# Conformer-style block with latent attention, gated convolution and two feed-forward layers

A Trainium2 kernel in raw Bass, and a series of changes to it. Each change is traced through the code, then its result is given.

One block holds a program for each engine, and semaphores alone order them. Many values for the PE are cut into a `HI` and a `LO` part, and `PASSES` lists the three products that are summed. Attention takes the heads in pairs over `TURNS`, with `NU` units a turn: in a typical unit the PE forms row maxima, scores and the product with `vs`, the scalar engine forms exponentials, and the vector engine reduces, cuts operands and divides. During unit `m` the maxima of unit `m + 1` are prepared, and in every even unit but the last the next head is turned through bank `MISC` of `ps` into `qkT`. The convolution's taps, its layer norm and the cutting of the output weights are fitted between these steps.

## The inputs

The reference program's inputs, by name, type and shape:

~~~text
x: float32 [1, 1024, 1024]
c: float32 [1, 1024]
positions: int32 [1, 1024]
w_ada: float32 [1, 1024, 9216]
b_ada: float32 [1, 9216]
ffn1_wg: float32 [1, 1024, 2816]
ffn1_wu: float32 [1, 1024, 2816]
ffn1_wd: float32 [1, 2816, 1024]
w_in: float32 [1, 1024, 1440]
g_q_lat: float32 [1, 256]
g_kv_lat: float32 [1, 128]
w_q_up: float32 [1, 256, 768]
w_kv_up: float32 [1, 128, 1024]
g_q_head: float32 [1, 96]
g_k_head: float32 [1, 96]
conv_w: float32 [1, 31, 1, 512]
conv_b: float32 [1, 512]
g_conv_ln: float32 [1, 512]
b_conv_ln: float32 [1, 512]
w_out: float32 [1, 1024, 1024]
ffn2_wg: float32 [1, 1024, 2816]
ffn2_wu: float32 [1, 1024, 2816]
ffn2_wd: float32 [1, 2816, 1024]
g_final: float32 [1, 1024]
~~~

## The kernel

This version passes the check below. Parts that the changes do not touch are left out, as marked.

~~~python
from contextlib import ExitStack
import numpy as np
import concourse.bass as bass
from concourse import mybir
from concourse.alu_op_type import AluOpType as ALU
ACT = mybir.ActivationFunctionType
AX_X = mybir.AxisListType.X
F32 = mybir.dt.float32
F32R = mybir.dt.float32r
I32 = mybir.dt.int32
P = 128
HALF = 512
EPS = 1e-6
HI, LO = 0, 1
PASSES = ((HI, HI), (HI, LO), (LO, HI))
def build(nc, A, out):
    D = A["x"].shape[2]
    S = A["x"].shape[1]
    FF = A["ffn1_wg"].shape[2]
    KC = D // P
    NT = S // P
    NH = S // HALF
    THALF = NT // NH
    CPG = 2
    GROUPS = FF // (CPG * P)
    GW = CPG * P
    CH = A["conv_b"].shape[1]
    CONV_K = A["conv_w"].shape[1]
    QL, KVL = A["g_q_lat"].shape[1], A["g_kv_lat"].shape[1]
    QK = A["g_q_head"].shape[1]
    NHD = A["w_q_up"].shape[2] // QK
    VH = (D - CH) // NHD
    NOPE = A["w_kv_up"].shape[2] // NHD - VH
    ROPE = QK - NOPE
    W_IN_L = QL + KVL + ROPE
    N_MOD = A["w_ada"].shape[2] // D
# ... lines 37 to 45 left out
    CONV_PAD = CONV_K // 2
    INV_FREQ = [float(np.float32(1) / np.float32(np.float32(10000.0) ** np.float32(j / ROPE))) for j in range(0, ROPE, 2)]
    ROUND = 12582912.0
    TWO_PI = (6.28125, 0.0019354820251464844, 2 * np.pi - 6.28125 - 0.0019354820251464844)
    PI_IN = 3.1415925
    with ExitStack() as ctx:
        def sem(name):
            return ctx.enter_context(nc.semaphore(name))
        def region(size, *variants):
            made = []
            for v in variants:
                with ExitStack() as inner:
                    used = 0
                    for name, shape, dt in v:
                        used += int(np.prod(shape[1:])) * 4
                        made.append(inner.enter_context(nc.sbuf_tensor(name, shape, dt)))
                    assert used <= size, (v, used, size)
            ctx.enter_context(nc.sbuf_tensor(f"region_{made[0].name}", [P, size // 4], F32))
            return made
        def sb(name, shape, dt=F32):
            return ctx.enter_context(nc.sbuf_tensor(name, shape, dt))
        KB = 1024
        ident = sb("ident", [P, P])
        ones = sb("ones", [P, P])
        CC = CH // P
        V_BADA, V_C = 0, N_MOD * KC
        V_CB = V_C + KC
        V_LG, V_LB = V_CB + CC, V_CB + 2 * CC
        V_GQ, V_GKV = V_CB + 3 * CC, V_CB + 3 * CC + QL // P
        NV = V_GKV + KVL // P
# ... lines 76 to 83 left out
        NZ = W_IN_L // 2
        ACW = S + CONV_K + 1
# ... lines 86 to 97 left out
        X = (xh, xl)
# ... lines 99 to 104 left out
        EX = (E0, E1)
# ... lines 106 to 111 left out
        CZ = (czh, czl)
# ... lines 113 to 130 left out
        ps = ctx.enter_context(nc.psum_tensor("ps", [P, 8, HALF], F32))
        MISC = 7
# ... lines 133 to 149 left out
        h_dram = nc.dram_tensor("h_saved_rows", (P, NT, D), F32).ap()
# ... lines 151 to 155 left out
            def __init__(self, before, banks, first_slot=0):
                self.tiles, self.units = before * NT, before * NH * KC
                self.banks = banks
                self.first_slot = first_slot
            def slot(self, t):
                return (t + self.first_slot) % NT
        def gate_up_sems(n):
            g = Sems()
            g.g_in, g.u_in, g.gu_hi, g.gu_lo, g.gu_mm, g.silu, g.mul = (sem(f"{n}_{what}") for what in (
                "g_in", "u_in", "gu_hi", "gu_lo", "gu_mm", "silu", "mul"))
            return g
        def ffn_sems(n):
            g = gate_up_sems(n)
            g.d_in, g.d_scaled, g.d_hi, g.d_lo, g.a_hi, g.a_lo, g.down_mm, g.added = (sem(f"{n}_{what}") for what in (
                "d_in", "d_scaled", "d_hi", "d_lo", "a_hi", "a_lo", "down_mm", "added"))
            return g
        ns = [Norm(0, ((2, 3, 4, 5, 6), (4, 5, 6))), Norm(1, ((2, 3, 7), (4, 5, 6)), THALF), Norm(2, ((2, 3, 7), (4, 5, 6)))]
        FINAL = 3 * NT
        fs = [ffn_sems("ffn1"), ffn_sems("ffn2")]
        U = gate_up_sems("glu")
        h_saved, h_back = sem("h_saved"), [sem(f"h_back{n}") for n in range(2)]
        small_in, lat_in = sem("small_in"), [sem("lat_in0"), sem("lat_in1")]
        up_in = [sem("wq_in"), sem("wkv_in")]
        pads, pos_ok, trig_ok, cw_ok = sem("pads"), sem("pos_ok"), sem("trig_ok"), sem("cw_ok")
        wl_hi, wl_lo, lat_mm, z_sq, z_rstd = (sem(n) for n in (
            "wl_hi", "wl_lo", "lat_mm", "z_sq", "z_rstd"))
        z_turned, z_hi, z_lo = sem("z_turned"), sem("z_hi"), sem("z_lo")
        up_scaled, up_hi, up_lo, up_mm, up_out = (sem(n) for n in ("up_scaled", "up_hi", "up_lo", "up_mm", "up_out"))
        qk_sq, qk_sum_t, qk_sum, qk_rstd, rope = (sem(n) for n in ("qk_sq", "qk_sum_t", "qk_sum", "qk_rstd", "rope"))
        grot_in, dve_step, cs_ok, tap0, rot_step = sem("grot_in"), sem("dve_step"), sem("cs_ok"), sem("tap0"), sem("rot_step")
        conv = sem("conv")
        prod_ok, conv_add = sem("prod_ok"), sem("conv_add")
        slot_q, slot_k, k_ones = sem("slot_q"), sem("slot_k"), sem("k_ones")
        qk_turned, qk_y, qk_hi, qk_lo = sem("qk_turned"), sem("qk_y"), sem("qk_hi"), sem("qk_lo")
        max_mm, s_max, m_row, m_hi, m_lo = (sem(n) for n in ("max_mm", "s_max", "m_row", "m_hi", "m_lo"))
        s_mm, s_exp, pv_mm, pv_rec, pv_out = (sem(n) for n in ("s_mm", "s_exp", "pv_mm", "pv_rec", "pv_out"))
        v_ok, pv_copied = sem("v_ok"), sem("pv_copied")
        ln_mean, ln_mm, ln_act, ln_pool, ln_dve = (sem(n) for n in ("ln_mean", "ln_mm", "ln_act", "ln_pool", "ln_dve"))
        wo_in, wo_scaled, wo_hi, wo_lo = [sem("wo_in0"), sem("wo_in1")], sem("wo_scaled"), sem("wo_hi"), sem("wo_lo")
        mix_hi, mix_lo, mix_mm, mix_added = sem("mix_hi"), sem("mix_lo"), sem("mix_mm"), sem("mix_added")
        gfin_in, o_ok = sem("gfin_in"), sem("o_ok")
        def sp_load_gu(e, f, w, g):
            if not (isinstance(g, int) and g == 0):
                e.wait_ge(f.gu_lo, g * (2 * CPG))
            e.dma_start(rawg[:], w[0][:, :, bass.ds(g * GW, GW)]).then_inc(f.g_in, 16)
            e.dma_start(rawu[:], w[1][:, :, bass.ds(g * GW, GW)]).then_inc(f.u_in, 16)
        def sp_load_d(e, f, w, g):
            if not (isinstance(g, int) and g == 0):
                e.wait_ge(f.d_lo, g * CPG)
            e.dma_start(rawd[:], w[2][:, bass.ds(g * CPG, CPG), :]).then_inc(f.d_in, 16)
        def act_hi_gu(e, f, g, c, gate_free, ms=(0, 1), arrived=None):
            for m in ms:
                raw = (rawg, rawu)[m]
                e.wait_ge((arrived or (f.g_in, f.u_in))[m], g * 16 + 16)
                if m == 0 and gate_free is not None:
                    e.wait_ge(f.gu_mm, gate_free)
                e.activation(W1[:, c, m, HI], raw[:, :, c * P:(c + 1) * P], ACT.Copy).then_inc(f.gu_hi, 1)
        def dve_lo_gu(e, f, g, c, m):
            raw = (rawg, rawu)[m]
            e.wait_ge(f.gu_hi, g * (2 * CPG) + (2 * c + m + 1))
            e.tensor_tensor(W1[:, c, m, LO], raw[:, :, c * P:(c + 1) * P], W1[:, c, m, HI].bitcast(F32),
                            ALU.subtract).then_inc(f.gu_lo, 1)
        def dve_scale_d(e, f, g):
            e.wait_ge(f.d_in, g * 16 + 16)
            for c in range(CPG):
                e.scalar_tensor_tensor(out=rawd[:, c], in0=rawd[:, c], scalar=0.5, in1=grow[:], op0=ALU.mult,
                                       op1=ALU.mult).then_inc(f.d_scaled, 1)
        def act_hi_d(e, f, g, wd=WD):
            for c in range(CPG):
                e.wait_ge(f.d_scaled, g * CPG + c + 1)
                e.activation(wd[:, c, HI], rawd[:, c], ACT.Copy).then_inc(f.d_hi, 1)
        def dve_lo_d(e, f, g, wd=WD, cs=range(CPG)):
            for c in cs:
                e.wait_ge(f.d_hi, g * CPG + c + 1)
                e.tensor_tensor(wd[:, c, LO], rawd[:, c], wd[:, c, HI].bitcast(F32), ALU.subtract).then_inc(f.d_lo, 1)
        STEPS = [(0, 0), (0, 1), (1, 0), (1, 1)]
        FIRST_STEPS = [(0, 0), (1, 0), (0, 1), (1, 1)]
        def pe_gateup(e, f, n, g, first=False, after={}, ahead=KC):
            for s, (c, h) in enumerate(FIRST_STEPS if first else STEPS):
                if not (first and s < 2):
# ... lines 236 to 255 left out
        def act_silu(e, f, n, g, s):
# ... lines 257 to 259 left out
            else:
                e.wait_ge(x_lo, n.units + NH * KC)
            e.activation(tmp[:, s % 2], ps[:, 2 * (s % 2)], ACT.Silu).then_inc(f.silu, 1)
        def dve_hidden(e, f, g, par, s, steps=STEPS):
            c, h = steps[s]
            tok = slice(h * HALF, (h + 1) * HALF)
            e.wait_ge(f.silu, g * 4 + s + 1)
            e.tensor_tensor(tmp[:, s % 2], ps[:, 2 * (s % 2) + 1], tmp[:, s % 2], ALU.mult).then_inc(f.mul, 1)
            e.wait_ge(f.mul, g * 4 + s + 1)
            e.tensor_copy(AT[:, par, c, HI, tok], tmp[:, s % 2]).then_inc(f.a_hi, 1)
            e.wait_ge(f.a_hi, g * 4 + s + 1)
            e.tensor_tensor(AT[:, par, c, LO, tok], tmp[:, s % 2], AT[:, par, c, HI, tok].bitcast(F32),
                            ALU.subtract).then_inc(f.a_lo, 1)
        DB = 3
        def pe_down(e, f, g, par, ks, wd=WD):
# ... lines 275 to 290 left out
        def dve_add(e, f, g, ks):
            for k in ks:
                t, h = divmod(k, 2)
                e.wait_ge(f.down_mm, g * (2 * NT) + k + 1)
                dst = H[:, t, h * HALF:(h + 1) * HALF]
                e.tensor_tensor(dst, ps[:, 4 + k % DB], dst, ALU.add).then_inc(f.added, 1)
        def act_square(e, n, t):
            aside = t >= THALF and n.tiles > 0
            if aside and t > THALF:
                e.wait_ge(sumsq, n.tiles + t)
            e.activation(grow[:] if aside else XS[:, n.slot(t)], H[:, t], ACT.Square, accum_out=stat[:, t:t + 1])\
                .then_inc(sumsq, 1)
        def act_scale_row(e, n, t):
            e.wait_ge(rms_inv, n.tiles + t + 1)
            e.activation(XS[:, n.slot(t)], H[:, t], ACT.Copy, scale=stat[:, 2 * NT + t:2 * NT + t + 1]).then_inc(scaled, 1)
        def act_norm(e, n, shift, scale, ready, before_unit, before_rows):
            for t in range(THALF):
                ready(t)
# ... lines 309 to 331 left out
        def pe_turn_unit(e, n, u):
# ... lines 333 to 341 left out
            mm.then_inc(turned, 1)
        def act_modulate(e, n, shift, scale, u):
            h, kc = divmod(u, KC)
            e.wait_ge(turned, n.units + u + 1)
            if u >= 2:
                e.wait_ge(x_lo, n.units + u - 1)
            e.activation(tmp[:, u % 2], ps[:, n.banks[h][kc % len(n.banks[h])]], ACT.Identity,
                         bias=modc[:, shift * KC + kc:shift * KC + kc + 1],
                         scale=modc[:, scale * KC + kc:scale * KC + kc + 1]).then_inc(modulated, 1)
        def dve_cut_x(e, n, units):
            for u in units:
                h, kc = divmod(u, KC)
                tok = slice(h * HALF, (h + 1) * HALF)
                e.wait_ge(modulated, n.units + u + 1)
                e.tensor_copy(xh[:, kc, tok], tmp[:, u % 2]).then_inc(x_hi, 1)
                e.wait_ge(x_hi, n.units + u + 1)
                e.tensor_tensor(xl[:, kc, tok], tmp[:, u % 2], xh[:, kc, tok].bitcast(F32), ALU.subtract)\
                    .then_inc(x_lo, 1)
        def sp_ada_piece(e, v, kc):
            j = (v - 2) * KC + kc
            if not (isinstance(v, int) and v == 2 and kc < 2):
                e.wait_ge(ada_step, v * KC + kc - 1)
            e.dma_start(ada_raw[:, kc % 2], ada_d[:, kc, bass.ds(v * D, D)]).then_inc(ada_in[kc % 2], 16)
# ... lines 365 to 403 left out
        def dve_ada_half(e, v, h):
# ... lines 405 to 408 left out
            e.wait_ge(col_half, v * 2 + (h - 3))
            e.tensor_reduce(modc[:, bass.ds(v * KC + h * (KC // 2), KC // 2)], part, AX_X, ALU.add).then_inc(col_sum, 1)
            if h == 1:
                e.wait_ge(col_sum, v * 2 - 4)
                cols = bass.ds(v * KC, KC)
                e.tensor_tensor(modc[:, cols], modc[:, cols], vect[:, cols], ALU.add).then_inc(mod_ok, 1)
        def dve_gate1_row(e, h):
            e.wait_ge(acc_used, 2 * G1 + h - 1)
            half = grow[:, h * HALF:(h + 1) * HALF]
            e.tensor_tensor(half, ps[:, MISC], half, ALU.add).then_inc(col_half, 1)
        def dve_row_diag(e, v, row=grow):
            e.tensor_tensor(row[:].rearrange("p (k j) -> p k j", k=KC), ident[:].unsqueeze(1).broadcast_to([P, KC, P]),
                            modc[:, v * KC:(v + 1) * KC].unsqueeze(2).broadcast_to([P, KC, P]), ALU.mult).then_inc(row_src, 1)
        ROW_BANKS = (MISC, 4)
        def pe_row(e, r, row=grow):
            e.wait_ge(row_src, r + 1)
            for h in range(2):
                mm = e.matmul(ps[:, ROW_BANKS[h]], ones[:], row[:, h * HALF:(h + 1) * HALF], start=True, stop=True)
            mm.then_inc(row_mm, 1)
        def dve_row_copy(e, r, row=grow):
            e.wait_ge(row_mm, r + 1)
            for h in range(2):
                e.tensor_copy(row[:, h * HALF:(h + 1) * HALF], ps[:, ROW_BANKS[h]]).then_inc(row_ok, 1)
        LAST = (GROUPS - 1) // 2 - 1
        def run_turns(e, turn):
            turn(0, False)
            with e.Fori(1, LAST) as i:
                turn(i, False)
            turn(LAST, True)
        def ada_pieces(i, j):
            if isinstance(i, int) and i == 0:
                return [((SHM, SMX)[j - 1], kc) for kc in range(KC)]
            return [(i + SMX, kc) for kc in range(KC // 2 * (j - 1), KC // 2 * j)]
# ... lines 442 to 468 left out
            def turn(i, last):
                period(i * 2 + 1, False, False)
                period(i * 2 + 2, False, last)
            run_turns(e, turn)
        def dve_period(e, f, g, par, last, pieces, made):
            def some(k):
                for v, kc in pieces[len(pieces) * k // 4:len(pieces) * (k + 1) // 4]:
                    dve_ada_piece(e, v, kc)
# ... lines 477 to 526 left out
        def vector_made(i, j):
            if isinstance(i, int) and i == 0:
                return (SHM, SMX)[j - 1]
            return i + SMX if j == 2 else None
        def dve_turns(e, f, ada):
            def turn(i, last):
                for j, par in ((1, 1), (2, 0)):
                    dve_period(e, f, i * 2 + j, par, last and j == 2, ada_pieces(i, j) if ada else [],
                               vector_made(i, j) if ada else None)
            run_turns(e, turn)
# ... lines 537 to 548 left out
        NU = 2 * NH
        TURNS = NHD // 2
        AUG = QK + 1
        def at(i, m):
            return (i + m // NU, m % NU)
        def pe_max(e, i, m, p, start=False):
# ... lines 555 to 557 left out
            if p == 0:
                e.wait_ge(qk_lo, i * 8 + (hp * 4 + 3 + h))
            if not start:
                e.wait_ge(s_max, i * 16 + (m * 4 + p))
# ... lines 562 to 567 left out
        def dve_max(e, i, m, p, start=False):
            i, m = at(i, m)
            e.wait_ge(max_mm, i * 16 + (m * 4 + p + 1))
            b = 2 * (p % 2) if start else 0
            e.tensor_reduce(negmax[:, m % 2, p:p + 1], ps[:, b:b + NH].rearrange("p b k -> p (b k)"), AX_X, ALU.max,
                            negate=True).then_inc(s_max, 1)
        def pe_max_row(e, i, m, first=False):
            i, m = at(i, m)
            e.wait_ge(s_max, i * 16 + (m * 4 + 4))
            if not first:
                e.wait_ge(m_lo, i * 4 + m)
            ahead = m % NH == 1 and not (isinstance(i, int) and i == TURNS - 1 and m // NH == 1)
            e.wait_ge(qk_y, i * 8 + (4 * (m // NH) + (8 if ahead else 4)))
            if isinstance(i, int) and (i, m) == (TURNS - 1, 2):
                e.wait_ge(ln_mean, 2 * CC)
            for p in range(THALF):
                mm = e.matmul(ps[0:1, MISC, p * P:(p + 1) * P], negmax[:, m % 2, p:p + 1], ident[:], start=True, stop=True)
            mm.then_inc(m_row, 1)
        def max_place(m, a):
            hp, h = divmod(m, NH)
            return qkT[QK:AUG, hp, 0, a, h * HALF:(h + 1) * HALF]
        def act_max_hi(e, i, m):
            i, m = at(i, m)
            e.wait_ge(m_row, i * 4 + (m + 1))
            e.activation(max_place(m, HI), ps[0:1, MISC], ACT.Copy).then_inc(m_hi, 1)
        def dve_max_lo(e, i, m):
            i, m = at(i, m)
            e.wait_ge(m_hi, i * 4 + (m + 1))
            e.tensor_tensor(max_place(m, LO), ps[0:1, MISC], max_place(m, HI).bitcast(F32), ALU.subtract).then_inc(m_lo, 1)
        def pe_scores(e, i, m, p):
            hp, h = divmod(m, NH)
# ... lines 599 to 608 left out
        def act_exp(e, i, m, p):
            e.wait_ge(s_mm, i * 16 + (m * 4 + p + 1))
            if p == 0 and not (isinstance(i, int) and i == 0 and m < 2):
                e.wait_ge(pv_mm, i * 4 + (m - 1))
            b = 2 + 2 * (p % 2)
            e.activation(EX[m % 2][:, 2 * p:2 * p + 2], ps[:, b:b + 2], ACT.Exp).then_inc(s_exp, 1)
        def pe_pv(e, i, m, p):
# ... lines 616 to 624 left out
            if p == THALF - 1:
                mm.then_inc(pv_mm, 1)
        def act_pv_copy(e, i, m):
            e.wait_ge(pv_mm, i * 4 + m)
            if not (isinstance(i, int) and i == 0 and m == 1):
                e.wait_ge(pv_out, i * 4 + (m - 1))
            e.activation(grow[:, 0:HALF], ps[:, 6], ACT.Copy).then_inc(pv_copied, 1)
        def dve_pv_recip(e, i, m, third):
            if third == 0:
                e.wait_ge(pv_copied, i * 4 + m)
            a, b = ((0, 192), (192, 352), (352, HALF))[third]
            e.reciprocal(grow[0:VH, HALF + a:HALF + b], grow[VH:2 * VH, a:b]).then_inc(pv_rec, 1)
        def dve_pv_scale(e, i, m):
            hp, h = (m - 1) % NU // NH, (m - 1) % NH
            chunk = i if m >= 1 else i - 1
            e.wait_ge(pv_rec, i * 12 + 3 * m)
            dst = att[hp * VH:(hp + 1) * VH, bass.ds(chunk, 1), h * HALF:(h + 1) * HALF].rearrange("p a q -> p (a q)")
            e.tensor_tensor(dst, grow[0:VH, 0:HALF], grow[0:VH, HALF:D], ALU.mult).then_inc(pv_out, 1)
        def act_v(e, i, hp, first=False):
            hd = i * 2 + hp
            if not first:
                e.wait_ge(pv_mm, hd * 2 - 2)
            e.activation(vs[:, hp, :, 0:VH], vn[:, :, bass.ds(hd, 1), :].rearrange("p t a d -> p t (a d)"), ACT.Copy)\
                .then_inc(v_ok, 1)
        FIRST_HEAD = (0, 2, 1, 3)
        FIRST_BANKS = (3, 2, MISC, 6)
        def head_unit(n, first):
            return (FIRST_HEAD[n], FIRST_BANKS[n]) if first else (n, MISC)
        def pe_turn_head(e, i, hp, n, first=False):
            u, bank = head_unit(n, first)
            if first:
                e.wait_ge((slot_k, slot_q)[u // 2], u % 2 + 1)
            else:
                e.wait_ge((slot_k, slot_q)[u // 2], i * 2 + (hp + 2))
                e.wait_ge(qk_y, i * 8 + (hp * 4 + n))
                if n == 0:
                    e.wait_ge(m_lo, i * 4 + (hp * 2 - 1))
            for k in range(THALF):
                mm = e.transpose(ps[0:QK, bank, k * P:(k + 1) * P], slot[:, 1 - u // 2, (u % 2) * THALF + k], ident[:])
            mm.then_inc(qk_turned, 1)
        def act_head_unit(e, i, hp, n, first=False):
            u, bank = head_unit(n, first)
            e.wait_ge(qk_turned, i * 8 + (hp * 4 + n + 1))
            if not (first and n < 2):
                e.wait_ge(qk_lo, i * 8 + (hp * 4 + n - 1))
            m = 1 - u // 2
            e.activation(tmp[0:QK, n % 2], ps[0:QK, bank], ACT.Copy, scale=gains[0:QK, m:m + 1]).then_inc(qk_y, 1)
        def dve_head_unit(e, i, hp, n, first=False):
            u, _bank = head_unit(n, first)
            qk, h = 1 - u // 2, u % 2
            tok = slice(h * HALF, (h + 1) * HALF)
            e.wait_ge(qk_y, i * 8 + (hp * 4 + n + 1))
            e.tensor_copy(qkT[0:QK, hp, qk, HI, tok], tmp[0:QK, n % 2]).then_inc(qk_hi, 1)
            e.wait_ge(qk_hi, i * 8 + (hp * 4 + n + 1))
            e.tensor_tensor(qkT[0:QK, hp, qk, LO, tok], tmp[0:QK, n % 2], qkT[0:QK, hp, qk, HI, tok].bitcast(F32),
                            ALU.subtract).then_inc(qk_lo, 1)
        def pool_inv_rms(e, hd, m, tiles, count):
            r, ms = (x[:, tiles].rearrange("p t (m h) -> p t m h", m=2)[:, :, m, bass.ds(hd, 1)] for x in (rqk, qs))
            e.tensor_tensor(r, ms, mhalf[:, tiles].unsqueeze(2), ALU.pow).then_inc(qk_rstd, 1)
            e.wait_ge(qk_rstd, count)
            return r
        def pool_slot_k(e, hd, tiles, r):
            n = tiles.stop - tiles.start
            e.tensor_tensor(slot[:, 1, tiles, 0:NOPE], kn[:, tiles, bass.ds(hd, 1), :].rearrange("p t a d -> p t (a d)"),
                            r.broadcast_to([P, n, NOPE]), ALU.mult)
            return e.tensor_tensor(slot[:, 1, tiles, NOPE:QK], kr[:, tiles], r.broadcast_to([P, n, ROPE]), ALU.mult)
        def pool_slot_q(e, hd, tiles, r):
            n = tiles.stop - tiles.start
            return e.tensor_tensor(slot[:, 0, tiles], qn[:, tiles, bass.ds(hd, 1), :].rearrange("p t a d -> p t (a d)"),
                                   r.broadcast_to([P, n, QK]), ALU.mult)
# ... lines 695 to 703 left out
        def pool_slots(e, i, hp):
# ... lines 705 to 707 left out
            r = pool_inv_rms(e, hd, 1, tiles, count + 1)
            e.wait_ge(qk_turned, 3 if isinstance(hd, int) and hd == 1 else hd * 4 - 2)
            pool_slot_k(e, hd, tiles, r).then_inc(slot_k, 1)
            r = pool_inv_rms(e, hd, 0, tiles, count + 2)
            e.wait_ge(qk_turned, hd * 4)
            pool_slot_q(e, hd, tiles, r).then_inc(slot_q, 1)
        CT = TURNS - 1
        TT = (CONV_K - 1) // CT
        PRODUCTS = ((2, 1, 2, 1), (0, 1, 2, 1))
        def products(m, p0, p1):
            start = m // NH * TT + m % NH * sum(PRODUCTS[0])
            return range(start + sum(PRODUCTS[m % NH][:p0]), start + sum(PRODUCTS[m % NH][:p1]))
        def act_prod(e, i, n, first):
# ... lines 721 to 723 left out
            e.activation(prod[:, n % 2], ac[:, c, bass.ds(i * TT + k, S)], ACT.Copy,
                         scale=cw[:, c, bass.ds(i * TT + k, 1)]).then_inc(prod_ok, 1)
        def pool_conv(e, i, n, first):
            c = 2 + n % 2
            e.wait_ge(prod_ok, i * (2 * TT) + (n + 1))
            if not (first and n < 2):
                e.wait_ge(conv_add, i * (2 * TT) + (n - 1))
            e.tensor_tensor(cv[:, c], cv[:, c], prod[:, n % 2], ALU.add).then_inc(conv_add, 1)
        DTT = 4
        DT = CONV_K - DTT * CT
        def dve_tap(e, i, chunks=(0, 1)):
            for c in chunks:
                e.wait_ge(conv, i * 2 + (c - 1))
                e.scalar_tensor_tensor(out=cv[:, c], in0=ac[:, c, bass.ds(i, S)], scalar=cw[:, c, bass.ds(i, 1)],
                                       in1=cv[:, c], op0=ALU.mult, op1=ALU.add).then_inc(conv, 1)
        def dve_conv(e, a, b):
            with e.Fori(a, b) as i:
                dve_tap(e, i)
        def dve_tap0(e, c, count):
            e.tensor_scalar(cv[:, c], ac[:, c, 0:S], cw[:, c, 0:1], vect[:, V_CB + c:V_CB + c + 1], ALU.mult, ALU.add)\
                .then_inc(count, 1)
        squares = (prod[:, 0], prod[:, 1], pp[:, 0], pp[:, 1])
        def pool_pair_sums(e, pairs, done):
            for n, (dst, a, b) in enumerate(pairs):
                if n == 2:
                    e.wait_ge(ln_pool, done + 2)
                e.tensor_tensor(dst, a, b, ALU.add).then_inc(ln_pool, 1)
        def pe_ln_mean(e, h):
            if h == 0:
                e.wait_ge(ln_pool, 3)
                e.wait_ge(m_lo, NU * (TURNS - 1) + 2)
                e.wait_ge(qk_y, 4 * NHD)
            else:
                e.wait_ge(ln_mean, CC)
            e.matmul(ps[:, MISC], ones[:], pp[:, 0, h * HALF:(h + 1) * HALF], start=True, stop=True).then_inc(ln_mm, 1)
        def dve_ln_mean(e, h):
            e.wait_ge(ln_mm, h + 1)
            for c in range(CC):
                x = cv[:, c, h * HALF:(h + 1) * HALF]
                e.scalar_tensor_tensor(out=x, in0=ps[:, MISC], scalar=-1.0 / CH, in1=x, op0=ALU.mult, op1=ALU.add)\
                    .then_inc(ln_mean, 1)
        def act_ln_square(e, c):
            e.wait_ge(ln_mean, 2 * CC)
            e.activation(squares[c], cv[:, c], ACT.Square).then_inc(ln_act, 1)
        def pe_ln_var(e):
            e.wait_ge(ln_pool, 6)
            e.wait_ge(m_lo, NU * TURNS)
            for t in range(NT):
                mm = e.matmul(ps[:, MISC, t:t + 1], pp[:, 0, t * P:(t + 1) * P], ones[:, 0:1], start=True, stop=True)
            mm.then_inc(ln_mm, 1)
        def dve_ln_var(e):
            e.wait_ge(ln_mm, 3)
            e.tensor_scalar(stat[:, 0:NT], ps[:, MISC, 0:NT], 1.0 / CH, 1e-5, ALU.mult, ALU.add).then_inc(ln_dve, 1)
        def dve_ln_diag(e):
            e.wait_ge(ln_pool, 7)
            e.tensor_tensor(pp[:, 1].rearrange("p (k j) -> p k j", k=NT), ident[:].unsqueeze(1).broadcast_to([P, NT, P]),
                            stat[:, NT:2 * NT].unsqueeze(2).broadcast_to([P, NT, P]), ALU.mult).then_inc(ln_dve, 1)
        def pe_ln_rstd(e):
            e.wait_ge(ln_dve, 2)
            e.wait_ge(s_max, 4 * NU * TURNS)
            for h in range(2):
                mm = e.matmul(ps[:, h], ones[:], pp[:, 1, h * HALF:(h + 1) * HALF], start=True, stop=True)
            mm.then_inc(ln_mm, 1)
        def dve_ln_scale(e):
            e.wait_ge(ln_mm, 4)
            for c in range(CC):
                e.tensor_tensor(cv[:, c], cv[:, c], ps[:, 0:2].rearrange("p b n -> p (b n)"), ALU.mult).then_inc(ln_dve, 1)
        def act_ln_swish(e):
            for c in range(CC):
                e.wait_ge(ln_dve, 3 + c)
                e.activation(cv[:, c], cv[:, c], ACT.Silu, bias=vect[:, V_LB + c:V_LB + c + 1],
                             scale=vect[:, V_LG + c:V_LG + c + 1]).then_inc(ln_act, 1)
        WO_AT = {(1, 3): 0, (2, 0): 1, (2, 2): 2, (2, 3): 3, (3, 0): 4, (3, 1): 5, (3, 2): 6}
        def pool_wo_scale(e, c):
            e.wait_ge(wo_in[c % 2], 16 * (c // 2 + 1))
            e.tensor_tensor(wor[:, c % 2], wor[:, c % 2], gm_row[:], ALU.mult).then_inc(wo_scaled, 1)
        def act_wo_hi(e, c):
# ... lines 801 to 805 left out
            if c == 7:
                e.wait_ge(pv_mm, 2 * NHD)
            e.activation(wo[:, c, HI], wor[:, c % 2], ACT.Copy).then_inc(wo_hi, 1)
        def dve_wo_lo(e, c):
            e.wait_ge(wo_hi, c + 1)
            e.tensor_tensor(wo[:, c, LO], wor[:, c % 2], wo[:, c, HI].bitcast(F32), ALU.subtract).then_inc(wo_lo, 1)
        def run_units(e, unit):
            for m in range(NU):
                unit(0, m, True, False)
            with e.Fori(1, TURNS - 1) as i:
                for m in range(NU):
                    unit(i, m, False, False)
            for m in range(NU):
                unit(TURNS - 1, m, False, True)
        def next_head(i, m):
            return (i, 1) if m // NH == 0 else (i + 1, 0)
        def mix_src(part, t):
            return (cv, att)[part][:, :, t * P:(t + 1) * P]
        MB = 3
        block = ctx.enter_context(nc.Block())
        @block.sync
        def _(e):
            e.wait_ge(consts, 1)
            rows = ((A["b_ada"], V_BADA, N_MOD * KC), (A["c"], V_C, KC), (A["conv_b"], V_CB, CC), (A["g_conv_ln"], V_LG, CC),
                    (A["b_conv_ln"], V_LB, CC), (A["g_q_lat"], V_GQ, QL // P), (A["g_kv_lat"], V_GKV, KVL // P))
            e.dma_start(grow[:], A["b_ada"][:, G1 * D:(G1 + 1) * D].broadcast_to([P, D])).then_inc(vec_in, 16)
            for a, to, n in rows:
                e.dma_start(vec[to:to + n, :], a.rearrange("a (r q) -> (a r) q", q=P)).then_inc(vec_in, 16)
            for m, g in enumerate(("g_q_head", "g_k_head")):
                e.dma_start(gains[0:NOPE, m:m + 1], A[g][:, 0:NOPE].rearrange("a d -> d a")).then_inc(vec_in, 16)
            for t in range(THALF):
                e.dma_start(H[:, t], x_d[:, t]).then_inc(x_in[t], 16)
            def load_first_gu(c, m, signal):
                e.dma_start((rawg, rawu)[m][:, :, c * P:(c + 1) * P], ffn_w[0][m][:, :, c * P:(c + 1) * P]).then_inc(signal, 16)
# ... lines 840 to 876 left out
            e.dma_start(wkr, A["w_kv_up"][0]).then_inc(up_in[1], 16)
            e.wait_ge(qk_turned, 4 * NHD)
            for c in range(KC):
                if c >= 2:
# ... lines 881 to 901 left out
        def _(e):
# ... lines 903 to 929 left out
            def unit(i, m, first, last):
                if m % NH == 1 and not last:
                    pool_slots(e, i + 1, m // NH)
                if not last:
                    for n in products(m, 0, THALF):
                        pool_conv(e, i, n, first)
# ... lines 936 to 939 left out
            for c in range(3):
                pool_wo_scale(e, c)
            e.wait_ge(ln_act, CC)
            pool_pair_sums(e, ((squares[0], squares[0], squares[1]), (squares[2], squares[2], squares[3]),
                               (pp[:, 0], squares[0], squares[2])), 3)
# ... lines 945 to 953 left out
        def _(e):
# ... lines 955 to 967 left out
            def second_half():
                e.wait_ge(f.down_mm, 2 * NT * GROUPS)
                act_hi_gu(e, U, 0, 1, None)
            def columns_made(u):
                if u == 0:
                    e.wait_ge(mod_ok, N_MOD + 1)
            act_norm(e, n, SHM, SMX, lambda t: e.wait_ge(f.added, (GROUPS - 1) * 2 * NT + 2 * t + 2), columns_made,
                     second_half)
            def sigmoid(s):
# ... lines 977 to 979 left out
                else:
                    e.wait_ge(x_lo, n.units + NH * KC)
                e.activation(tmp[:, s % 2], ps[:, 2 * (s % 2)], ACT.Sigmoid).then_inc(U.silu, 1)
            for b in range(2):
                sigmoid(b)
                e.wait_ge(lat_in[b], 16)
                e.activation(wl[:, HI, :, b * NZ:(b + 1) * NZ], (lata, latb)[b][:], ACT.Copy).then_inc(wl_hi, 1)
            sigmoid(2)
            e.wait_ge(trig_ok, 1)
# ... lines 989 to 993 left out
            for t in range(NT):
# ... lines 995 to 1001 left out
                if t >= 1:
                    e.wait_ge(z_sq, 2 * t)
                e.activation(tmp[:, 0, 0:QL], b[:, 0:QL], ACT.Square, accum_out=zstat[:, t:t + 1]).then_inc(z_sq, 1)
                e.activation(tmp[:, 1, 0:KVL], b[:, QL:QL + KVL], ACT.Square, accum_out=zstat[:, NT + t:NT + t + 1])\
                    .then_inc(z_sq, 1)
            e.wait_ge(z_sq, 2 * NT)
            sigmoid(4)
            for v in range(6):
                e.wait_ge(z_turned, v + 1)
                c, h = divmod(v, 2)
                e.activation(CZ[HI][:, c, h * HALF:(h + 1) * HALF], ps[:, 4 + v % 3], ACT.Copy).then_inc(z_hi, 1)
            sigmoid(5)
            e.wait_ge(up_scaled, QL // P)
            e.activation(wq[:, HI], wqr[:, :, 0:NHD * QK], ACT.Copy).then_inc(up_hi, 1)
            e.wait_ge(up_scaled, QL // P + 1)
            e.activation(wkv[:, HI], wkr, ACT.Copy).then_inc(up_hi, 1)
            sigmoid(6)
            sigmoid(7)
            e.wait_ge(z_rstd, 2)
            e.wait_ge(U.mul, 8)
            for t in range(NT):
                e.wait_ge(up_mm, t + 1)
                b = 4 * (t % 2)
                e.activation(qn[:, t].rearrange("p (b h) d -> p b (h d)", b=2), ps[:, b:b + 2, 0:NHD // 2 * QK], ACT.Copy,
                             scale=zstat[:, 4 * NT + t:4 * NT + t + 1]).then_inc(up_out, 1)
                kv = ps[:, b + 2:b + 4].rearrange("p b (h d) -> p (b h) d", d=NOPE + VH)
                e.activation(kn[:, t], kv[:, :, 0:NOPE], ACT.Copy, scale=zstat[:, 5 * NT + t:5 * NT + t + 1])
# ... lines 1029 to 1031 left out
                if t >= 2:
                    e.wait_ge(qk_sum_t, t - 1)
                sl = sq[:, t % 2]
                e.activation(sl[:, 0:NHD * QK], qn[:, t].rearrange("p h d -> p (h d)"), ACT.Square).then_inc(qk_sq, 1)
                e.activation(sl[:, NHD * QK:NHD * (QK + NOPE)], kn[:, t].rearrange("p h d -> p (h d)"), ACT.Square)\
                    .then_inc(qk_sq, 1)
            for u in range(4):
                act_head_unit(e, 0, 0, u, True)
            act_max_hi(e, 0, 0)
            act_v(e, 0, 0, True)
            def unit(i, m, first, last):
                for p in range(THALF):
                    if p == 0 and not (first and m < 2):
                        act_pv_copy(e, *at(i, m - 1))
                    if m % NH == 0 and not (last and m // NH == 1):
                        act_head_unit(e, *next_head(i, m), p)
                    if p == 3 and not (last and m == NU - 1):
                        act_max_hi(e, i, m + 1)
                    if last and m == 2 and p < 2:
                        act_ln_square(e, 2 * p)
                        act_ln_square(e, 2 * p + 1)
                    if p == 3 and m % NH == 1 and not (last and m // NH == 1):
                        act_v(e, *next_head(i, m), first=first and m == 1)
                    act_exp(e, i, m, p)
                    if last and (m, p) in WO_AT:
                        act_wo_hi(e, WO_AT[m, p])
                    if not last:
                        for n in products(m, p, p + 1):
                            act_prod(e, i, n, first)
# ... lines 1061 to 1066 left out
            def weights_between(u):
                if u == 2:
                    for c in range(CPG):
                        act_hi_gu(e, f, 0, c, None)
# ... lines 1071 to 1079 left out
        def _(e):
# ... lines 1081 to 1083 left out
            e.wait_ge(vec_in, 16 * 10)
            e.tensor_scalar(gains[0:QK, 0:1], gains[0:QK, 0:1], float(QK) ** -0.5, None, ALU.mult).then_inc(vec_ok, 1)
            e.wait_ge(silu_ok, 1)
            f, n = fs[0], ns[0]
# ... lines 1088 to 1111 left out
            FIRST_UNIT_AT = 2 * NT - KC + 2
# ... lines 1113 to 1123 left out
            def link(ins):
                k[0] += 1
                ins.then_inc(dve_step, 1)
                e.wait_ge(dve_step, k[0])
            def glu(s):
# ... lines 1129 to 1132 left out
                e.tensor_tensor(ac[:, 2 * g + c, CONV_PAD + h * HALF:CONV_PAD + (h + 1) * HALF],
                                ps[:, 2 * (s % 2) + 1], tmp[:, s % 2], ALU.mult).then_inc(U.mul, 1)
            for b in range(2):
                glu(b)
# ... lines 1137 to 1145 left out
            RH = ROPE // 2
# ... lines 1147 to 1188 left out
            e.wait_ge(up_hi, 1)
            e.tensor_tensor(wq[:, LO], wqr[:, :, 0:NHD * QK], wq[:, HI].bitcast(F32), ALU.subtract).then_inc(up_lo, 1)
            e.wait_ge(up_hi, 2)
            e.tensor_tensor(wkv[:, LO], wkr, wkv[:, HI].bitcast(F32), ALU.subtract).then_inc(up_lo, 1)
            dve_conv(e, 14, DT)
            glu(6)
# ... lines 1195 to 1213 left out
            link(e.tensor_tensor(x1, part[0], part[1], ALU.subtract))
            e.tensor_tensor(x2, part[2], part[3], ALU.add).then_inc(rope, 1)
            def rotate_q(t, stage):
                rot = qn[:, t, :, NOPE:QK]
# ... lines 1218 to 1245 left out
            for u in range(2):
                dve_head_unit(e, 0, 0, u, True)
            e.tensor_copy(qkT[QK:AUG, :, 1, HI], ones[QK:AUG, 0:1].unsqueeze(2).broadcast_to([1, 2, S])).then_inc(k_ones, 1)
            e.tensor_scalar(qkT[QK:AUG, :, 1, LO], ones[QK:AUG, 0:1].unsqueeze(2).broadcast_to([1, 2, S]), 0.0, None,
                            ALU.mult).then_inc(k_ones, 1)
            e.wait_ge(rope, 1 + NT)
            for u in range(2, 4):
                dve_head_unit(e, 0, 0, u, True)
            for p in range(THALF):
                dve_max(e, 0, 0, p, True)
            dve_max_lo(e, 0, 0)
            def unit(i, m, first, last):
                for p in range(THALF):
                    if not (last and m == NU - 1):
                        dve_max(e, i, m + 1, p)
                    if p == 3 and not (last and m == NU - 1):
                        dve_max_lo(e, i, m + 1)
                    if m % NH == 0:
                        if not (last and m // NH == 1):
                            dve_head_unit(e, *next_head(i, m), p)
                    elif not last:
                        dve_tap(e, i * DTT + (DT + m // NH * 2 + p // 2), (p % 2,))
                    if not (first and m < 2):
                        if p < 3:
                            dve_pv_recip(e, *at(i, m - 1), p)
                        else:
                            dve_pv_scale(e, *at(i, m - 1))
                    if last and m == 1 and p in (1, 2):
                        dve_ln_mean(e, p - 1)
                    if last and m == 3 and p == 1:
                        dve_ln_var(e)
                    if last and (m, p) in WO_AT:
                        dve_wo_lo(e, WO_AT[m, p])
                    if last and m == 3 and p == 2:
                        dve_ln_diag(e)
            run_units(e, unit)
            def cut_mix(t, part):
                if t == 0 and part == 0:
                    e.wait_ge(ln_act, 2 * CC)
                    e.wait_ge(s_mm, 4 * NU * TURNS)
                if t == 0 and part == 1:
                    e.wait_ge(pv_out, NU * TURNS)
                if t >= 2:
                    e.wait_ge(mix_mm, 2 * t - 2)
                dst = mixT[:, t % 2, HI, part * CC:(part + 1) * CC]
                e.tensor_copy(dst, mix_src(part, t)).then_inc(mix_hi, 1)
                e.wait_ge(mix_hi, 2 * t + part + 1)
                dst = mixT[:, t % 2, LO, part * CC:(part + 1) * CC]
                e.tensor_tensor(dst, mix_src(part, t), mixT[:, t % 2, HI, part * CC:(part + 1) * CC].bitcast(F32),
                                ALU.subtract).then_inc(mix_lo, 1)
            dve_pv_recip(e, TURNS, -1, 0)
            dve_pv_recip(e, TURNS, -1, 1)
# ... lines 1298 to 1326 left out
            def final(t):
                e.wait_ge(rms_inv, FINAL + t + 1)
                e.scalar_tensor_tensor(out=H[:, t], in0=H[:, t], scalar=stat[:, 2 * NT + t:2 * NT + t + 1], in1=grow[:],
                                       op0=ALU.mult, op1=ALU.mult).then_inc(o_ok, 1)
# ... lines 1331 to 1337 left out
        def _(e):
# ... lines 1339 to 1343 left out
            AHEAD = len(n.banks[0])
# ... lines 1345 to 1348 left out
            def gate1_row():
                pe_ada_half(e, G1, 0)
                pe_ada_half(e, G1, 1)
# ... lines 1352 to 1423 left out
            def unit(i, m, first, last):
                for p in range(THALF):
                    if m % NH == 0 and not (last and m // NH == 1):
                        pe_turn_head(e, *next_head(i, m), p)
                    if not (last and m == NU - 1):
                        pe_max(e, i, m + 1, p)
                    pe_scores(e, i, m, p)
                    if p == THALF - 1 and not (last and m == NU - 1):
                        pe_max_row(e, i, m + 1)
                    if last and m == 1 and p in (1, 2):
                        pe_ln_mean(e, p - 1)
                    if last and m == 3 and p == 1:
                        pe_ln_var(e)
                    if not (first and m == 0):
                        pe_pv(e, i, m, p)
# ... lines 1439 to 1471 left out
_INS = ["x", "c", "positions", "w_ada", "b_ada", "ffn1_wg", "ffn1_wu", "ffn1_wd", "w_in", "g_q_lat", "g_kv_lat",
        "w_q_up", "w_kv_up", "g_q_head", "g_k_head", "conv_w", "conv_b", "g_conv_ln", "b_conv_ln", "w_out",
        "ffn2_wg", "ffn2_wu", "ffn2_wd", "g_final"]
def kernel(**inputs):
# ... lines 1476 to 1479 left out
    for name in _INS:
        a = np.ascontiguousarray(inputs[name])
        arrays[f"in_{name}"] = a
        A[name] = nc.dram_tensor(f"in_{name}", a.shape, mybir.dt.from_np(a.dtype), kind="ExternalInput").ap()
    out = nc.dram_tensor("out", inputs["x"].shape, F32, kind="ExternalOutput").ap()
# ... lines 1485 to 1488 left out
~~~

## The check

Each version is built for the chip and then run in the instruction-level simulator with its race detector on. The run must end, and the outputs must be finite and agree with the reference within bounds. A version can fail by a data race (a PSUM bank conflict among them), a semaphore race, a deadlock, NaN or inf, wrong values, a read of memory that it has not written, or a refusal by the build. The simulator fills memory that was never written with NaN and refuses most reads of bytes that still belong to an earlier tile.

## Change 1, to the kernel above

~~~diff
--- before.py
+++ after.py
@@ -577,7 +577,7 @@
             if not first:
                 e.wait_ge(m_lo, i * 4 + m)
             ahead = m % NH == 1 and not (isinstance(i, int) and i == TURNS - 1 and m // NH == 1)
-            e.wait_ge(qk_y, i * 8 + (4 * (m // NH) + (8 if ahead else 4)))
+            e.wait_ge(qk_lo, i * 8 + (4 * (m // NH) + (8 if ahead else 4)))
             if isinstance(i, int) and (i, m) == (TURNS - 1, 2):
                 e.wait_ge(ln_mean, 2 * CC)
             for p in range(THALF):
@@ -656,7 +656,7 @@
                 e.wait_ge((slot_k, slot_q)[u // 2], u % 2 + 1)
             else:
                 e.wait_ge((slot_k, slot_q)[u // 2], i * 2 + (hp + 2))
-                e.wait_ge(qk_y, i * 8 + (hp * 4 + n))
+                e.wait_ge(qk_lo, i * 8 + (hp * 4 + n))
                 if n == 0:
                     e.wait_ge(m_lo, i * 4 + (hp * 2 - 1))
             for k in range(THALF):
@@ -752,7 +752,7 @@
             if h == 0:
                 e.wait_ge(ln_pool, 3)
                 e.wait_ge(m_lo, NU * (TURNS - 1) + 2)
-                e.wait_ge(qk_y, 4 * NHD)
+                e.wait_ge(qk_lo, 4 * NHD)
             else:
                 e.wait_ge(ln_mean, CC)
             e.matmul(ps[:, MISC], ones[:], pp[:, 0, h * HALF:(h + 1) * HALF], start=True, stop=True).then_inc(ln_mm, 1)
@@ -1258,13 +1258,13 @@
                 for p in range(THALF):
                     if not (last and m == NU - 1):
                         dve_max(e, i, m + 1, p)
-                    if p == 3 and not (last and m == NU - 1):
-                        dve_max_lo(e, i, m + 1)
                     if m % NH == 0:
                         if not (last and m // NH == 1):
                             dve_head_unit(e, *next_head(i, m), p)
                     elif not last:
                         dve_tap(e, i * DTT + (DT + m // NH * 2 + p // 2), (p % 2,))
+                    if p == 3 and not (last and m == NU - 1):
+                        dve_max_lo(e, i, m + 1)
                     if not (first and m < 2):
                         if p < 3:
                             dve_pv_recip(e, *at(i, m - 1), p)
~~~

In `pe_max_row`, `pe_turn_head` and `pe_ln_mean` the PE waits on `qk_lo` in place of `qk_y`, and in the vector `unit` `dve_max_lo` moves behind `dve_head_unit` and `dve_tap`. Two things are to be checked: whether every `qk_lo` count that `pe_max_row` awaits is reached without the `m_row` it is to raise, and whether `dve_max_lo` still raises `m_lo` before any instruction ahead of it needs that count.

In step `(i, m)` the PE calls `pe_max_row` for row `m + 1` at `p == 3`. Row 1 awaits `qk_lo` `i * 8 + 8` and row 3 `i * 8 + 12`: all four units of the head turned in that same step. The fourth needs `qk_y` from `act_head_unit`, which needs the `pe_turn_head` transposes. Those stand ahead of `pe_max_row` on the PE, as `act_head_unit` does ahead of `act_max_hi`, and `dve_head_unit` now stands ahead of `dve_max_lo`. Rows 2 and 4 await the same 8 or 12 one step later, and row 3 of the last turn awaits `4 * NHD`, already reached. The opening row awaits 4, raised by `dve_head_unit` ahead of the opening `dve_max_lo`. The counts that `pe_turn_head` awaits belong to units turned before its own. No count needs its own `m_row`.

Ahead of `dve_max_lo` now stand `dve_head_unit` with `n = 3` and `dve_tap`. `pe_turn_head` awaits `m_lo` only at `n == 0`, for row 0 or row 2, both cut in earlier steps. `dve_tap` awaits `conv`, the vector engine's own count. As `dve_head_unit` awaits `qk_y` first, each `qk_lo` count also covers the scalar read of `MISC`.

Verdict: it passes the check.

Result: the version passed the check.

## Change 2, on top of change 1

~~~diff
--- before.py
+++ after.py
@@ -662,22 +662,21 @@
             for k in range(THALF):
                 mm = e.transpose(ps[0:QK, bank, k * P:(k + 1) * P], slot[:, 1 - u // 2, (u % 2) * THALF + k], ident[:])
             mm.then_inc(qk_turned, 1)
+        def head_place(hp, u):
+            return hp, 1 - u // 2, slice((u % 2) * HALF, (u % 2 + 1) * HALF)
         def act_head_unit(e, i, hp, n, first=False):
             u, bank = head_unit(n, first)
+            hp_, m, tok = head_place(hp, u)
             e.wait_ge(qk_turned, i * 8 + (hp * 4 + n + 1))
-            if not (first and n < 2):
-                e.wait_ge(qk_lo, i * 8 + (hp * 4 + n - 1))
-            m = 1 - u // 2
-            e.activation(tmp[0:QK, n % 2], ps[0:QK, bank], ACT.Copy, scale=gains[0:QK, m:m + 1]).then_inc(qk_y, 1)
+            e.activation(qkT[0:QK, hp_, m, HI, tok], ps[0:QK, bank], ACT.Copy, scale=gains[0:QK, m:m + 1])\
+                .then_inc(qk_hi, 1)
         def dve_head_unit(e, i, hp, n, first=False):
-            u, _bank = head_unit(n, first)
-            qk, h = 1 - u // 2, u % 2
-            tok = slice(h * HALF, (h + 1) * HALF)
-            e.wait_ge(qk_y, i * 8 + (hp * 4 + n + 1))
-            e.tensor_copy(qkT[0:QK, hp, qk, HI, tok], tmp[0:QK, n % 2]).then_inc(qk_hi, 1)
+            u, bank = head_unit(n, first)
+            hp_, m, tok = head_place(hp, u)
             e.wait_ge(qk_hi, i * 8 + (hp * 4 + n + 1))
-            e.tensor_tensor(qkT[0:QK, hp, qk, LO, tok], tmp[0:QK, n % 2], qkT[0:QK, hp, qk, HI, tok].bitcast(F32),
-                            ALU.subtract).then_inc(qk_lo, 1)
+            e.scalar_tensor_tensor(out=qkT[0:QK, hp_, m, LO, tok], in0=ps[0:QK, bank], scalar=gains[0:QK, m:m + 1],
+                                   in1=qkT[0:QK, hp_, m, HI, tok].bitcast(F32), op0=ALU.mult, op1=ALU.subtract)\
+                .then_inc(qk_lo, 1)
         def pool_inv_rms(e, hd, m, tiles, count):
             r, ms = (x[:, tiles].rearrange("p t (m h) -> p t m h", m=2)[:, :, m, bass.ds(hd, 1)] for x in (rqk, qs))
             e.tensor_tensor(r, ms, mhalf[:, tiles].unsqueeze(2), ALU.pow).then_inc(qk_rstd, 1)
~~~

`act_head_unit` now writes the scaled head from PSUM straight into the `HI` part of `qkT`, and `dve_head_unit` forms `LO` from the same bank, without `tmp` or `qk_y`. Two things are to be checked: whether all earlier users of the `qkT` bytes are done once `act_head_unit` has its `qk_turned` count, and whether each bank in `ps` keeps the turned head until `dve_head_unit` has read it.

Half `hp` of `qkT` serves units `2 * hp` and `2 * hp + 1`. Head `(i, 1)` is turned in unit `(i, 0)`, after units 2 and 3 of turn `i - 1`; head `(i + 1, 0)` in unit `(i, 2)`, after units 0 and 1. The Trainium skill, "TensorE: Matmul & The Clock Gate", states that matmuls complete in program order, so `qk_turned` on the last transpose covers every earlier score and maximum matmul. For later heads, earlier vector accesses are covered by the `qk_lo` wait ahead of those transposes; before the first head the printed lines show no access to `qkT`. The maxima lie on row `QK`, outside `0:QK`.

Later heads use bank `MISC`. The transposes of unit `n + 1` await `qk_lo` through unit `n`, and `pe_max_row` awaits all four. The first head has four separate banks, `(3, 2, MISC, 6)`: `pe_max` awaits `qk_lo` 3, which frees 3, 2 and `MISC`, and `pe_pv`, for bank 6, starts in unit `(0, 1)`, behind a wait for 8. `dve_head_unit` reads after `qk_hi`, so the scalar read has ended. Each bank is kept until both readers are done.

Verdict: it passes the check.

Result: the version passed the check.

## Change 3, on top of change 2

~~~diff
--- before.py
+++ after.py
@@ -186,7 +186,7 @@
         conv = sem("conv")
         prod_ok, conv_add = sem("prod_ok"), sem("conv_add")
         slot_q, slot_k, k_ones = sem("slot_q"), sem("slot_k"), sem("k_ones")
-        qk_turned, qk_y, qk_hi, qk_lo = sem("qk_turned"), sem("qk_y"), sem("qk_hi"), sem("qk_lo")
+        qk_turned, qk_hi, qk_lo = sem("qk_turned"), sem("qk_hi"), sem("qk_lo")
         max_mm, s_max, m_row, m_hi, m_lo = (sem(n) for n in ("max_mm", "s_max", "m_row", "m_hi", "m_lo"))
         s_mm, s_exp, pv_mm, pv_rec, pv_out = (sem(n) for n in ("s_mm", "s_exp", "pv_mm", "pv_rec", "pv_out"))
         v_ok, pv_copied = sem("v_ok"), sem("pv_copied")
@@ -1257,13 +1257,13 @@
                 for p in range(THALF):
                     if not (last and m == NU - 1):
                         dve_max(e, i, m + 1, p)
+                    if p == 3 and not (last and m == NU - 1):
+                        dve_max_lo(e, i, m + 1)
                     if m % NH == 0:
                         if not (last and m // NH == 1):
                             dve_head_unit(e, *next_head(i, m), p)
                     elif not last:
                         dve_tap(e, i * DTT + (DT + m // NH * 2 + p // 2), (p % 2,))
-                    if p == 3 and not (last and m == NU - 1):
-                        dve_max_lo(e, i, m + 1)
                     if not (first and m < 2):
                         if p < 3:
                             dve_pv_recip(e, *at(i, m - 1), p)
~~~

The semaphore `qk_y` is no longer made, and in the vector `unit` `dve_max_lo` stands before `dve_head_unit` and `dve_tap` instead of behind them. Two things are to be checked: whether the `m_hi` that `dve_max_lo` awaits can be raised, through `act_max_hi` and the `qk_lo` wait in `pe_max_row`, before that step's `dve_head_unit` runs, and whether no remaining line uses `qk_y`.

In step `(0, 0)` at `p == 3` the vector queue now holds `dve_max` for row 1, `dve_max_lo` for row 1, and only then `dve_head_unit` for head `(0, 1)`, `n = 3`. `dve_max_lo` awaits `m_hi` 2. `act_max_hi` raises it after `m_row` 2, which `pe_max_row` raises for `m = 1`. There `ahead` is true, so `e.wait_ge(qk_lo, i * 8 + (4 * (m // NH) + (8 if ahead else 4)))` asks for 8.

`qk_lo` stands at 7: four units of the first head, and `n` = 0, 1, 2 of head `(0, 1)`. The eighth comes from the `dve_head_unit` behind `dve_max_lo`, and the Trainium skill, "PSUM — Partial Sum Buffer", states that the VectorE queue is strict FIFO. The vector engine waits for the scalar engine's `m_hi`, that engine for the PE's `m_row`, and the PE for the vector engine's eighth `qk_lo`.

As for `qk_y`, the version it starts from has all three PE waits on `qk_lo` and both head functions on `qk_hi` and `qk_lo`, so the name plays no part. The circle is closed in the first step.

Verdict: it deadlocks.

Result: the version deadlocked.

~~~text
DeadlockException: Deadlock detected!
simulate(): machine quiescent with 45 timeline(s) still parked — deadlock:
  core 0 I-1552: parked on SemWait { wait: SyncWait { sync_type: semaphore, id: 225, ant_name: Some("m_row"), wait_mode: sem_ge_imm, wait_value: Some(2), wait_reg: None }, receive_overhead_ns: 8 }
  core 0 I-1554: parked on DeviceAcquire { device: Engine { engine: Activation, component: WAIT_STAGE }, role: OTHER, parts: DeviceParts { mask: 65535, mode: 0 } }
  core 0 I-1556: parked on DeviceAcquire { device: Engine { engine: Activation, component: WAIT_STAGE }, role: OTHER, parts: DeviceParts { mask: 65535, mode: 0 } }
  core 0 I-1558: parked on DeviceAcquire { device: Engine { engine: Activation, component: WAIT_STAGE }, role: OTHER, parts: DeviceParts { mask: 65535, mode: 0 } }
[cut]
~~~

## Change 4, to the kernel above

~~~diff
--- before.py
+++ after.py
@@ -656,7 +656,7 @@
                 e.wait_ge((slot_k, slot_q)[u // 2], u % 2 + 1)
             else:
                 e.wait_ge((slot_k, slot_q)[u // 2], i * 2 + (hp + 2))
-                e.wait_ge(qk_y, i * 8 + (hp * 4 + n))
+                e.wait_ge(qk_lo, i * 8 + (hp * 4 + n))
                 if n == 0:
                     e.wait_ge(m_lo, i * 4 + (hp * 2 - 1))
             for k in range(THALF):
~~~

In `pe_turn_head`, outside the first head, the wait before the transposes is made on `qk_lo` in place of `qk_y`, with the same count. Two things are to be checked: whether `dve_head_unit` can raise `qk_lo` to that count without needing a PE instruction queued behind `pe_turn_head`, and whether the count ensures that the scalar engine has finished reading bank `MISC` before the transposes overwrite it.

`pe_turn_head` for unit `n` awaits `qk_lo` `i * 8 + (hp * 4 + n)`, that is, all units before it. For `n` of 1 to 3, the latest is raised by `dve_head_unit` at vector step `p = n - 1`. Ahead of that stands `dve_max`, fed by `pe_max` of the same `p`, which the PE issues before turning unit `n`. `dve_pv_recip`, between two units, awaits a copy of a product finished one step earlier. The `qk_y` it awaits comes from the transposes of unit `n - 1`, also earlier. `dve_max_lo` stands in front only at `p == 3`; that count is next awaited at `n == 0` of the following head, two steps on. Its `m_row` comes from `pe_max_row` of the earlier step, which itself still awaits `qk_y`. No wait points at later PE work.

`act_head_unit` reads `ps[0:QK, bank]` and raises `qk_y` when done. `dve_head_unit` awaits `qk_y` of its own number before raising `qk_lo`, so `qk_lo` at a count implies `qk_y` at that count. At `n == 0`, `m_lo` covers the row of maxima in `MISC`. Every scalar read has therefore ended when the transposes write.

Verdict: it passes the check.

Result: the version passed the check.
